# A change to a kernel

A Trainium2 kernel in raw Bass. Each change is traced through the code before it is run; then its result is given, and at the end why.

## The inputs

From the reference program:

~~~python
D_MODEL = 2048
BATCH = 1
SEQ = 256
DEPTH = 2
CHUNK = 64
N_A = DEPTH // 2
N_B = DEPTH - N_A
CONV_WIDTH = 31
SB_HEADS = 16
SB_HEAD_DIM = D_MODEL // SB_HEADS
Q_BLOCK = 128
PEER_HEADS = 8
N_KEYS = 128
N_EXPERTS = N_KEYS * N_KEYS
PEER_TOPK = 16
D_QUERY = 256
D_QHALF = D_QUERY // 2
TOKEN_BLOCK = 128
ALPHA = (2.0 * DEPTH) ** 0.25
DEEPNORM_BETA = (8.0 * DEPTH) ** -0.25
LN_EPS = 1e-5
kernel_name = "yoco_conformer_stickbreaking_peer"
_drawn_inputs = setup_inputs
def setup_inputs(seed: int = 0) -> dict:
    key = jax.random.key(seed)
    ks = jax.random.split(key, 20)
    D = D_MODEL
    f32 = jnp.float32
    nrm = lambda k, shape, scale: jax.random.normal(k, shape, f32) * scale
    return {
        "x": jax.random.normal(ks[0], (BATCH, SEQ, D), f32),
        "conv_w_in": nrm(ks[1], (N_A, D, 2 * D), D ** -0.5),
        "conv_b_in": nrm(ks[2], (N_A, 2 * D), 0.02),
        "conv_w_dw": nrm(ks[3], (N_A, CONV_WIDTH, 1, D), CONV_WIDTH ** -0.5),
        "conv_b_dw": nrm(ks[4], (N_A, D), 0.02),
        "conv_ln_g": 1.0 + nrm(ks[5], (N_A, D), 0.02),
        "conv_ln_b": nrm(ks[6], (N_A, D), 0.02),
        "conv_w_out": nrm(ks[7], (N_A, D, D), D ** -0.5 * DEEPNORM_BETA),
        "conv_b_out": nrm(ks[8], (N_A, D), 0.02),
        "attn_w_kv": jnp.concatenate([
            nrm(ks[9], (D, D), D ** -0.5),
            nrm(ks[10], (D, D), D ** -0.5 * DEEPNORM_BETA)], axis=1),
        "attn_w_q": nrm(ks[11], (N_B, D, D), D ** -0.5),
        "attn_w_o": nrm(ks[12], (N_B, D, D), D ** -0.5 * DEEPNORM_BETA),
        "peer_w_q": nrm(ks[13], (DEPTH, D, PEER_HEADS * D_QUERY), D ** -0.5),
        "peer_sub_keys": nrm(ks[14], (DEPTH, PEER_HEADS, 2, N_KEYS, D_QHALF), D_QHALF ** -0.5),
        "peer_u": nrm(ks[15], (DEPTH, N_EXPERTS, D), D ** -0.5),
        "peer_v": nrm(ks[16], (DEPTH, N_EXPERTS, D), DEEPNORM_BETA),
        "ln_g": 1.0 + nrm(ks[17], (DEPTH, 2, D), 0.02),
        "ln_b": nrm(ks[18], (DEPTH, 2, D), 0.02),
    }
def setup_inputs(seed=0):
    import zlib
    import numpy as np
    out = dict(_drawn_inputs(seed))
    spreads = {}
    factors = {}
    for name, (base, spread) in spreads.items():
        noise = np.random.default_rng([zlib.crc32(name.encode()), seed]).standard_normal(out[name].shape)
        drawn = base * np.exp(spread * noise) if base else spread * noise
        out[name] = __import__('jax').numpy.asarray(drawn.astype(out[name].dtype))
    for name, factor in factors.items():
        out[name] = (out[name] * factor).astype(out[name].dtype)
    return out
~~~

## The kernel

This version passes the check below. Parts that the changes do not touch are left out, as marked.

~~~python
from contextlib import ExitStack
import concourse.bass as bass
from concourse import mybir
F32 = mybir.dt.float32
F32R = mybir.dt.float32r
U32 = mybir.dt.uint32
ALU = mybir.AluOpType
ACT = mybir.ActivationFunctionType
AX_X = mybir.AxisListType.X
P = 128
LN_EPS = 1e-5
# ... lines 12 to 17 stand in the diff
FIRST_ADDS = 16
LN_STEPS = 13
LN_HEAD = 9
HEAD_STEPS = 31
PART_LOGITS = 1
PART_INDEX = 15
PART_STEPS = 18
PILOT = 4
# ... lines 26 to 28 left out
def build(nc, x, conv_w_in, conv_b_in, conv_w_dw, conv_b_dw, conv_ln_g, conv_ln_b, conv_w_out, conv_b_out,
          attn_w_kv, attn_w_q, attn_w_o, peer_w_q, peer_sub_keys, peer_u, peer_v, ln_g, ln_b, out):
    _, S, D = x.shape
    KC = D // P
    TB = S // P
    W = conv_w_dw.shape[1]
    PAD = W - 1
    HEADS = D // P
    LAYERS, PH, _, NKEY, DQ = peer_sub_keys.shape
    HC = PH * 2
# ... lines 39 to 44 stand in the diff
    ALPHA = (2.0 * LAYERS) ** 0.25
    SCALE = float(P) ** -0.5
    def head_at(h):
        return HEAD_STEPS * h + (PART_STEPS if h >= EARLY_HEADS else 0)
    def part_at(tb, half):
        n = 2 * tb + half
        return HEAD_STEPS * (PH if n else EARLY_HEADS) + PART_STEPS * n
    Q = D // 512
    PANELS = 8
    assert TB == 2 and KC == 16 and Q == 4 and NKEY == P and DQ == P and HC == KC
# ... lines 55 to 63 left out
    with ExitStack() as ctx:
        def sb(name, shape, dt=F32):
            return ctx.enter_context(nc.sbuf_tensor(name, shape, dt))
        def sem(name):
            return ctx.enter_context(nc.semaphore(name))
        ps = ctx.enter_context(nc.psum_tensor("ps", [P, 8, 512], F32))
        x_tok = sb("x_tok", [P, TB, D])
        ln_rows_at = nc.sbuf_base
        ln_rows = sb("ln_rows", [P, 2, D])
        x_chan_at = nc.sbuf_base
# ... lines 74 to 78 left out
        ident = sb("ident", [P, P])
# ... lines 80 to 84 left out
        NB_IN = 2 * KC
# ... lines 86 to 91 left out
        index = sb("index", [P, TB, SLOTS], U32)
# ... lines 93 to 96 left out
        coef = sb("coef", [P, TB, SLOTS])
# ... lines 98 to 101 left out
        by_slot = sb("by_slot", [P, TB, 3, P])
        row_e = nc.alloc_sbuf_tensor_at("row_e", [P, TB, 2, SLOTS], F32, offset=vec_at)
        x_hi = nc.alloc_sbuf_tensor_at("x_hi", [P, KC, S], F32R, offset=x_chan_at)
        x_lo = nc.alloc_sbuf_tensor_at("x_lo", [P, KC, S], F32R, offset=work_at + 4 * 12288)
        conv_lo = nc.alloc_sbuf_tensor_at("conv_lo", [P, KC, S], F32R, offset=work_at + 4 * 4096)
        o_hi = nc.alloc_sbuf_tensor_at("o_hi", [P, KC, S], F32R, offset=work_at)
        o_lo = nc.alloc_sbuf_tensor_at("o_lo", [P, KC, S], F32R, offset=work_at + 4 * 8192)
        w_hi = nc.alloc_sbuf_tensor_at("w_hi", [P, 2, D], F32R, offset=ring_at + 4 * 2 * 2 * D)
        w_lo = nc.alloc_sbuf_tensor_at("w_lo", [P, 2, D], F32R, offset=ring_at + 4 * 3 * 2 * D)
        mix = [nc.alloc_sbuf_tensor_at("mix0", [P, NKEY, P], F32, offset=work_at),
               nc.alloc_sbuf_tensor_at("mix1", [P, NKEY, P], F32, offset=ring_at)]
# ... lines 113 to 118 stand in the diff
            n = 1
            for d in shape:
                n *= d
            v = work[:, at:at + n]
            if len(shape) == 2:
                return v.rearrange("p (a b) -> p a b", a=shape[0])
            if len(shape) == 3:
                return v.rearrange("p (a b c) -> p a b c", a=shape[0], b=shape[1])
            return v
        conv = view(0, KC, S)
# ... lines 129 to 139 left out
        pool_prod = view(14960, 3, S)
        pool_tap = view(15740, W + 1)
        vec_raw = view(10500, P)
        taps_raw = view(10700, 4, P)
        bias_row = view(11300, D)
        q_now = view(0, 8, S)
        key_s = view(2048, TB, HC, TOPK)
        key_i = view(2560, TB, HC, TOPK).bitcast(U32)
        key_f = view(3072, HC, TOPK)
        best_s = view(3328, TB, PH, TOPK)
# ... lines 150 to 155 stand in the diff
        hot = view(16384, SLOTS, TOPK)
        sk_raw = view(16384, HC, P)
        sk_t = view(8704, HC, P)
        k_t = view(0, HEADS, S)
        v_tok = view(4096, TB, D)
        q_t = view(8192, HEADS, S)
        AW = S + P
        att = view(16384, 5, AW)
        soft = view(16384 + 5 * AW, 3, AW)
# ... lines 165 to 167 left out
        panel = [sem(f"panel{i}") for i in range(RING)]
        u_row = [sem(f"u_row{i}") for i in range(U_RING)]
# ... lines 170 to 191 left out
        sk_ready, sk_taken = sem("sk_ready"), sem("sk_taken")
        score_ready = sem("score_ready")
        score_taken = sem("score_taken")
        route = [sem(f"route{i}") for i in range(LAYERS)]
# ... lines 196 to 201 stand in the diff
        hot_made, hot_ready = sem("hot_made"), sem("hot_ready")
        mix_ready, mix_taken = sem("mix_ready"), sem("mix_taken")
        x_scaled, dense_sum = sem("x_scaled"), sem("dense_sum")
        act_tick = sem("act_tick")
# ... lines 206 to 215 left out
        def landed(n):
            if n < P_OUT:
                return n // RING + 1
            return P_OUT // RING + (n - P_OUT) // 2 + 1
        def raw_half(u):
            slot, m = (u // 2) % 2, u % 2
            if any(u in r for r in TOKEN_MAJOR):
                return panel_tok(slot)[:, m, :]
            return panel_chan(slot)[:, :, m * P:(m + 1) * P]
        def half_as(buf, u):
            v = buf[:, u % 2, :]
            return v if any(u in r for r in TOKEN_MAJOR) else v.rearrange("p (c n) -> p c n", c=KC)
        def buffer_free(u):
# ... lines 229 to 234 stand in the diff
            return more_add[:, k - 4, :]
        def dense_bank(tb, q):
            return Q + (Q // 2) * tb + q - Q // 2
        def wait_shifted(eng, k):
            if k < KC // 2:
                eng.wait_ge(shifted, k + 1)
            elif k % 4 == 0:
# ... lines 242 to 244 left out
        block = ctx.enter_context(nc.Block())
        @block.sync
        def _(sp):
            for tb in range(TB):
                sp.dma_start(x_tok[:, tb, :], x[0, tb * P:(tb + 1) * P, :]).then_inc(x_loaded, 16)
            def by_columns(w):
                return w.rearrange("(c p) n -> p c n", p=P)
            def load_chan(w, n, col):
                sp.dma_start(panel_chan(n % RING), by_columns(w)[:, :, col:col + 256]).then_inc(panel[n % RING], 16)
# ... lines 254 to 262 left out
            for i, w in enumerate((conv_b_dw, conv_ln_g, conv_ln_b)):
                at = NB_IN + i * KC
                sp.dma_start(vec_raw[at:at + KC, :], w.rearrange("l (r p) -> (l r) p", p=P)).then_inc(vec_loaded, 16)
            taps_by_row = conv_w_dw.rearrange("l w o (c p) -> (l w o c) p", p=P)
            RT = W * KC // 4
# ... lines 268 to 274 left out
            with sp.Fori(1, 2 * PANELS // RING) as i:
                for s in range(RING):
                    sp.wait_ge(proj, 2 * RING * i + (2 * s - 2 * RING + (2 if s % 2 else 3)))
# ... lines 278 to 294 left out
            def load_v(layer):
# ... lines 296 to 298 left out
                with sp.Fori(0, full) as i:
                    for k in range(D_RING):
                        sp.wait_ge(d_used, i * D_RING + (layer * NKEY + k + 1))
                        sp.dma_start(all_v[:, k, :], rows[bass.ds(i * (D_RING * P) + k * P, P), HALF:D]).then_inc(v_all[k], 16)
                sp.wait_ge(mix_taken, 2 + BATCHES * TB * (layer + 1))
# ... lines 304 to 328 left out
            for tb in range(TB):
                for half in range(2):
                    sp.wait_ge(ln_steps[3], LN_STEPS * tb + LN_HEAD + 2 * half + 2)
                    cols = slice(half * (D // 2), (half + 1) * (D // 2))
                    sp.dma_start(out[0, tb * P:(tb + 1) * P, cols], x_tok[:, tb, cols]).then_inc(stored, 16)
            sp.wait_ge(stored, 16 * TB * 2)
        @block.gpsimd
        def _(pool):
# ... lines 337 to 339 left out
            pool.iota(iota_i, pattern=[[1, P]], base=0, channel_multiplier=0).then_inc(consts, 1)
# ... lines 341 to 349 left out
            pool.tensor_scalar(alpha_ident[:, :], ident[:, :], ALPHA, None, ALU.mult).then_inc(consts, 1)
            STEPS = 2 * W - 1
            pool.sem_inc(pool_free, 1)
# ... lines 353 to 355 left out
            def convolve(first, last):
                with pool.Fori(first, last) as i:
                    pool.wait_ge(glu_done, i * 4 + 5)
                    pool.sem_inc(pool_tick, 1)
                    pool.wait_ge(pool_fed, i * 2 + 2)
                    pool.sem_inc(pool_tick, 1)
                    pool.wait_ge(pool_steps, i * STEPS + STEPS)
                    pool.sem_inc(pool_tick, 1)
                    pool.tensor_scalar(pool_sum, pool_pad[:, 0:S], pool_tap[:, 0:1], pool_tap[:, W:W + 1],
                                       ALU.mult, ALU.add).then_inc(pool_steps, 1)
# ... lines 366 to 372 left out
                    pool.sem_inc(pool_tick, 1)
# ... lines 374 to 388 left out
            for layer in range(LAYERS):
# ... lines 390 to 392 left out
                for tb in range(TB):
                    if tb == 0:
                        pool.wait_ge(w_split, U_WQ[layer] + HALVES)
                    for part in range(2):
                        pool.wait_ge(route[layer], part_at(tb, part) + PART_INDEX)
                        groups = GROUPS // 2
                        base = (layer * TB + tb) * GROUPS + part * groups
                        copied = layer * (TB * GROUPS + SLOTS // 3 + 1) + tb * GROUPS + part * groups
                        def gather(first, last, opening):
                            with pool.Fori(first, last) as i:
                                for half in range(2):
                                    pool.tensor_copy(index_now[:, half, :],
                                                     index[:, tb, bass.ds(i * (2 * U_RING) + (part * (SLOTS // 2) + half * U_RING), U_RING)]) \
                                        .then_inc(index_copied, 1)
                                    pool.wait_ge(index_copied, i * 2 + (copied + half + 1))
                                    pool.sem_inc(pool_tick, 1)
# ... lines 409 to 415 stand in the diff
                                            bass.IndirectOffsetOnAxis(ap=index_now[:, half, s:s + 1], axis=0)).then_inc(u_row[s], 16)
                        if tb == 0 and part == 0:
                            gather(0, 1, True)
                            gather(1, groups // 2, False)
# ... lines 420 to 422 left out
                copied = layer * (TB * GROUPS + SLOTS // per + 1) + TB * GROUPS
                def gather_adds(half, first_slot, count, copies, n):
                    pool.tensor_copy(index_add[:, half, :, 0:count], index_v[:, :, first_slot]).then_inc(index_copied, 1)
                    pool.wait_ge(index_copied, copies)
                    pool.sem_inc(pool_tick, 1)
# ... lines 428 to 433 stand in the diff
                with pool.Fori(0, SLOTS // (2 * per)) as i:
                    for half in range(2):
                        gather_adds(half, bass.ds(i * (2 * per) + half * per, per), per, i * 2 + (copied + half + 1),
                                    i * (2 * G_RING) + (layer * TILES + half * G_RING + 1))
                rest = SLOTS // per * per
                gather_adds(0, slice(rest, SLOTS), SLOTS - rest, copied + SLOTS // per + 1, layer * TILES + TB * rest + 1)
# ... lines 440 to 445 stand in the diff
                        pe.wait_ge(x_loaded, 16 * TB)
                    for j in range(KC // 4):
                        if n:
                            pe.wait_ge(ln_steps[n - 1], LN_STEPS * tb + LN_HEAD + j + 1)
                        for c in range(4):
                            mm = pe.transpose(ps[:, Q * tb + j, c * P:(c + 1) * P],
                                              x_tok[:, tb, (4 * j + c) * P:(4 * j + c + 1) * P], ident[:, :])
                        mm.then_inc(xt_ready, 1)
# ... lines 454 to 456 left out
            def multiply_chan(u, j):
                for k in range(KC):
                    for t, (w, xx) in enumerate(passes(k, u, x_hi, x_lo, slice(0, P), slice(0, S))):
                        mm = pe.matmul(ps[:, j, 0:S], w, xx, start=(k == 0 and t == 0), stop=(k == KC - 1 and t == 2))
                mm.then_inc(proj, 1)
# ... lines 462 to 467 left out
            def split_tok(u0, hi, lo, ready, add):
                def multiply(k, tb):
                    for q in range(Q):
                        if k == KC - 1 and q:
                            mm.then_inc(bank_sum, 1)
                        for t, (w, xx) in enumerate(passes(k, u0 + k, hi, lo, None, slice(tb * P, (tb + 1) * P))):
                            mm = pe.matmul(ps[:, Q * tb + q, :], xx, w[:, q * 512:(q + 1) * 512],
                                           start=(not add and k == 0 and t == 0), stop=(k == KC - 1 and t == 2),
                                           skip_group_check=True)
                    return mm
                for k in range(KC):
                    pe.wait_ge(w_split, u0 + k + 1)
                    ready(k)
                    mm = multiply(k, 0)
                    if k < KC - 2:
                        multiply(k, 1).then_inc(proj, 1)
                mm.then_inc(first_sum, 1)
# ... lines 485 to 494 left out
            pe.transpose(ps[:, 6, 0:nv], vec_raw[0:nv, :], ident[0:nv, 0:nv]).then_inc(vec_t, 1)
            RT = W * KC // 4
            for r in range(4):
                mm = pe.transpose(ps[:, 7, r * RT:(r + 1) * RT], taps_raw[0:RT, r, :], ident[0:RT, 0:RT])
            mm.then_inc(vec_t, 1)
            def hidden(first, last):
                with pe.Fori(first, last) as i:
                    for pair in range(2):
                        for m in range(2):
                            bank = 2 * pair + m
                            pe.wait_ge(glu_done, i * 4 + (bank + 1))
                            for kind in range(2):
# ... lines 507 to 509 left out
                                for k in range(KC):
                                    mm = pe.matmul(ps[:, bank, kind * S:(kind + 1) * S], panel_chan(s)[:, k, m * P:(m + 1) * P],
                                                   x_chan[:, k, :], start=(k == 0), stop=(k == KC - 1))
                                mm.then_inc(proj, 1)
# ... lines 514 to 517 left out
            for k in range(PILOT):
                mm = pe.matmul(ps[:, 7, 0:S], pilot_ones, conv[:, k, :], start=(k == 0), stop=(k == PILOT - 1))
            mm.then_inc(ch_stat, 1)
# ... lines 521 to 530 left out
            for n, k in enumerate(CONV_ORDER):
                wait_shifted(pe, k)
                mm = pe.matmul(ps[:, 7, 0:S], mean_ones, conv[:, k, :], start=(n == 0), stop=(n == KC - 1), skip_group_check=True)
                if n == KC - 1:
                    mm.then_inc(ch_stat, 1)
                pe.wait_ge(squared, n + 1)
                mm = pe.matmul(ps[:, 6, 0:S], mean_ones, squares[:, k, :], start=(n == 0), stop=(n == KC - 1), skip_group_check=True)
            mm.then_inc(ch_stat, 1)
# ... lines 539 to 543 left out
            def peer(layer):
                turn_x(1 + 2 * layer)
                pe.wait_ge(sk_loaded, 16 * (layer + 1))
                for j in range(HC // 4):
                    pe.wait_ge(x_split, 16 * layer + j + 1)
                    for c in range(4):
                        mm = pe.transpose(ps[:, j, c * P:(c + 1) * P], sk_raw[:, 4 * j + c, :], ident[:, :])
                    mm.then_inc(sk_ready, 1)
                pe.wait_ge(x_split, 16 * layer + 8)
                pe.wait_ge(sk_taken, 4 * (layer + 1))
                with pe.Fori(0, PANELS // RING) as i:
                    for s in range(RING):
# ... lines 556 to 560 left out
                        for m in range(2):
                            j = 2 * s + m
                            pe.wait_ge(chunk_taken, i * 8 + (8 + 48 * layer + j + 1))
                            for tb in range(TB):
                                mm = pe.matmul(ps[:, j, S + tb * P:S + (tb + 1) * P], q_now[:, j, tb * P:(tb + 1) * P],
                                               sk_t[:, bass.ds(i * 8 + j, 1), :].rearrange("p a b -> p (a b)"),
                                               start=True, stop=True)
                            mm.then_inc(score_ready, 1)
                pe.wait_ge(score_taken, 8 + HC * (layer + 1))
# ... lines 570 to 593 stand in the diff
                                  start=True, stop=True, skip_group_check=True)
                def weigh(row, tile):
                    for tb in range(TB):
                        for q in range(Q // 2, Q):
                            mm = pe.matmul(ps[:, dense_bank(tb, q), :], mix[tb][:, row, :], tile[:, q * 512 - HALF:(q + 1) * 512 - HALF],
                                           start=False, stop=True, skip_group_check=True)
                    return mm
                full = NKEY // D_RING - 1
                pe.wait_ge(mix_taken, 2 + BATCHES * TB * (layer + 1))
# ... lines 603 to 606 left out
                for k in range(D_RING):
                    pe.wait_ge(v_last[k % 2], (2 * layer + k // 2 + 1) * 16)
                    mm = weigh(full * D_RING + k, last_v[:, k % 2, :]).then_inc(d_used, 1)
# ... lines 610 to 616 left out
            for t in range(-2, HEADS + 3):
# ... lines 618 to 634 left out
                if 0 <= t - 3:
# ... lines 636 to 642 left out
                    pe.matmul(ps[:, b, P:S], v_tok[:, 1, h * P:(h + 1) * P], att[:, h % 5, S:AW],
                              start=False, stop=True, skip_group_check=True).then_inc(o_ready, 1)
                if 0 <= t - 1 < HEADS:
# ... lines 646 to 651 left out
                    pe.matmul(ps[:, b, P:S], ones[:, :], soft[:, h % 3, S:AW], start=False, stop=True, skip_group_check=True)
                    pe.matmul(ps[:, b, S:AW], tri[:, :], soft[:, h % 3, S:AW], start=True, stop=True,
                              skip_group_check=True).then_inc(rest_ready, 1)
            for b in range(6):
                if b == 4:
                    pe.wait_ge(o_split, HEADS)
                residual(b // Q, b % Q)
            split_tok(U_O, o_hi, o_lo, lambda k: None, True)
            peer(1)
        @block.scalar
# ... lines 662 to 667 stand in the diff
                    tb, j = b // Q, b % Q
                    act.wait_ge(xt_ready, 8 * n + b + 1)
                    to = x_hi if n else x_chan
                    act.activation(to[:, 4 * j:4 * j + 4, tb * P:(tb + 1) * P],
                                   ps[:, b, :].rearrange("p (a b) -> p a b", a=4), ACT.Copy).then_inc(xt_taken, 1)
# ... lines 673 to 678 left out
            def round_half(u):
# ... lines 680 to 683 left out
                act.activation(half_as(w_hi, u), raw_half(u), ACT.Copy).then_inc(w_rounded, 1)
            def exp_of(layer, tb, half):
                act.wait_ge(route[layer], part_at(tb, half) + PART_LOGITS)
                part = logits[:, half * (PH // 2):(half + 1) * (PH // 2), :]
                act.activation(part, part, ACT.Exp).then_inc(route_exp, 1)
            take_x(0)
            act.wait_ge(vec_t, 1)
            act.activation(vec[:, :], ps[:, 6, 0:NB_IN + 3 * KC], ACT.Copy).then_inc(vec_taken, 1)
            act.wait_ge(vec_t, 2)
            act.activation(taps[:, :], ps[:, 7, 0:W * KC], ACT.Copy).then_inc(vec_taken, 1)
            act.wait_ge(vec_taken, 2)
            with act.Fori(0, KC // 4) as i:
                for b in range(4):
                    act.wait_ge(proj, i * 8 + (2 * b + 2))
                    act.sem_inc(act_tick, 1)
                    act.wait_ge(glu_done, i * 4 + (b + 3))
                    act.sem_inc(act_tick, 1)
                    act.activation(sig[:, b % 2, :], ps[:, b, S:2 * S], ACT.Sigmoid,
                                   bias=vec[:, bass.ds(i * 4 + (KC + b), 1)]).then_inc(sig_ready, 1)
# ... lines 703 to 715 left out
            def swish(k):
# ... lines 717 to 720 left out
                act.activation(x_hi[:, k, :], conv[:, k, :], ACT.Copy).then_inc(ch_act, 1)
# ... lines 722 to 727 left out
            def peer(layer):
# ... lines 729 to 733 left out
                for j in range(4):
                    act.wait_ge(sk_ready, 4 * layer + j + 1)
                    act.activation(sk_t[:, 4 * j:4 * j + 4, :], ps[:, j, :].rearrange("p (a b) -> p a b", a=4),
                                   ACT.Copy).then_inc(sk_taken, 1)
                for c in range(0, HC, 2):
                    for m in range(c, c + 2):
# ... lines 740 to 742 left out
                        act.activation(q_now[:, m % 8, :], ps[:, m % 8, 0:S], ACT.Copy).then_inc(chunk_taken, 1)
                        if m + 2 < HALVES:
                            round_half(U_WQ[layer] + m + 2)
                    for m in range(c, c + 2):
                        act.wait_ge(score_ready, HC * layer + m + 1)
                        act.activation(score[:, :, m * NKEY:(m + 1) * NKEY],
                                       ps[:, m % 8, S:2 * S].rearrange("p (t k) -> p t k", t=TB), ACT.Copy).then_inc(score_taken, 1)
                    if c == 2 * EARLY_HEADS:
# ... lines 751 to 760 stand in the diff
                    act.wait_ge(mix_ready, i * 2 + (at + b + 1))
                    act.activation(mix[tb][:, :, bass.ds(i * (2 * BATCH) + b * BATCH, BATCH)],
                                   ps[:, b, :].rearrange("p (k a) -> p a k", k=BATCH), ACT.Copy).then_inc(mix_taken, 1)
                def weigh_hot(tb, i, b):
                    for k in range(BATCH):
# ... lines 766 to 785 stand in the diff
                with act.Fori(0, BATCHES // 2) as i:
                    for b in range(2):
                        act.wait_ge(hot_made, i * 4 + (made + 2 * b + 2))
                        weigh_hot(1, i, b)
# ... lines 790 to 798 left out
            for u in range(U_K + 2, U_Q + 2):
                round_half(u)
                c = u - 2
                if c < U_V:
                    act.wait_ge(proj, IN_HALVES + c + 1)
                    act.activation(k_t[:, c - U_K, :], ps[:, c % 8, 0:S], ACT.Copy).then_inc(chunk_taken, 1)
                elif c == U_Q - 1:
                    act.wait_ge(first_sum, 2)
                    for b in range(8):
                        if b == Q:
                            act.wait_ge(proj, 2 * P_Q)
                        act.activation(v_tok[:, b // Q, (b % Q) * 512:(b % Q + 1) * 512], ps[:, b, :], ACT.Copy).then_inc(v_taken, 1)
            act.preload_act_table_set("natural_log_exp_and_others")
            for t in range(-1, HEADS + 3):
                if t + 3 < HEADS + 2:
                    round_half(U_Q + t + 3)
                if t + 1 < HEADS:
                    h = t + 1
                    act.wait_ge(proj, IN_HALVES + U_Q + h + 1)
                    act.activation(q_t[:, h, :], ps[:, 6 + h % 2, 0:S], ACT.Copy, scale=SCALE).then_inc(chunk_taken, 1)
# ... lines 819 to 822 left out
                if 0 <= t - 3:
                    h = t - 3
                    act.wait_ge(o_ready, h + 1)
                    act.activation(o_hi[:, h, :], ps[:, 4 + h % 2, 0:S], ACT.Copy).then_inc(o_copied, 1)
# ... lines 827 to 832 left out
                if t + 1 < HEADS:
# ... lines 834 to 836 left out
                        act.wait_ge(o_ready, h - 4)
                    act.activation(att[:, h % 5, :], ps[:, h % 2, 0:AW], ACT.Copy).then_inc(z_copied, 1)
            for u in range(2, HALVES):
                round_half(U_O + u)
# ... lines 841 to 847 stand in the diff
            dve.wait_ge(vec_taken, 2)
            taps_by = taps[:, :].rearrange("p (w c) -> p w c", c=KC)
            STEPS = W + 1
            def convolve(first, last):
                with dve.Fori(first, last) as i:
                    def gated(b, to):
                        dve.wait_ge(sig_ready, i * 4 + (b + 1))
                        dve.scalar_tensor_tensor(out=to, in0=ps[:, b, 0:S], scalar=vec[:, bass.ds(i * 4 + b, 1)],
                                                 in1=sig[:, b % 2, :], op0=ALU.add, op1=ALU.mult).then_inc(glu_done, 1)
# ... lines 857 to 860 left out
                    dve.tensor_copy(pool_tap[:, W:], vec[:, bass.ds(i * 4 + NB_IN, 1)]).then_inc(pool_fed, 1)
                    for b in range(1, 4):
                        e = b % 2
                        at = b * STEPS
                        dve.wait_ge(conv_steps, i * (3 * STEPS) + at)
# ... lines 866 to 868 left out
                        dve.wait_ge(conv_steps, i * (3 * STEPS) + (at + 1))
                        dve.wait_ge(glu_done, i * 4 + (4 + b + 1))
                        dve.tensor_scalar(acc_c[:, e, :], hpad[:, e, 0:S], tap_c[:, e, 0:1],
                                          vec[:, bass.ds(i * 4 + (NB_IN + b), 1)], ALU.mult, ALU.add).then_inc(conv_steps, 1)
                        for w in range(1, W):
                            dve.wait_ge(conv_steps, i * (3 * STEPS) + (at + 1 + w))
                            to = acc_c[:, e, :] if w < W - 1 else conv[:, bass.ds(i * 4 + b, 1), :].rearrange("p a b -> p (a b)")
                            dve.scalar_tensor_tensor(out=to, in0=hpad[:, e, w:w + S], scalar=tap_c[:, e, w:w + 1],
                                                     in1=acc_c[:, e, :], op0=ALU.mult, op1=ALU.add).then_inc(conv_steps, 1)
                        if first:
                            dve.wait_ge(conv_steps, i * (3 * STEPS) + (at + STEPS))
# ... lines 880 to 894 left out
            dve.tensor_tensor(out=ch_msq, in0=ch_mean, in1=ch_mean, op=ALU.mult).then_inc(ch_steps, 1)
# ... lines 896 to 902 left out
            def divide(q):
                dve.wait_ge(ch_steps, CH_DIVIDED[q] - 1)
                c = conv[:, 4 * q:4 * q + 4, :]
                dve.tensor_tensor(out=c, in0=c, in1=ch_rstd[:, 0:1, :].to_broadcast([P, 4, S]), op=ALU.mult).then_inc(ch_steps, 1)
# ... lines 907 to 934 left out
            def norm(n, tb, wait_bank):
# ... lines 936 to 942 left out
                at = LN_STEPS * tb
# ... lines 944 to 968 left out
            def top16(values, indices, table, rows, at, done):
# ... lines 970 to 977 left out
                dve.wait_ge(done, at + 3 * rows)
                for r in range(rows):
                    dve.max(values(r)[:, 8:16], table(r)).then_inc(done, 1)
                dve.wait_ge(done, at + 4 * rows)
                for r in range(rows):
                    dve.max_index(indices(r)[:, 8:16], values(r)[:, 8:16], table(r)).then_inc(done, 1)
                dve.wait_ge(done, at + 5 * rows)
            def route_head(layer, h):
                done = route[layer]
                at = head_at(h)
# ... lines 988 to 994 left out
                dve.wait_ge(done, at + 21)
                top16(lambda r: best_s[:, r, h, :], lambda r: best_j[:, r, h, :], lambda r: pair_s[:, r, :], TB, at + 21, done)
            def route_part(layer, tb, half):
                done = route[layer]
                at = part_at(tb, half)
# ... lines 1000 to 1007 left out
                dve.wait_ge(done, at + 3)
# ... lines 1009 to 1012 left out
                dve.wait_ge(done, at + 6)
# ... lines 1014 to 1016 left out
                for c in range(2):
                    dve.tensor_tensor(out=hot_s, in0=row_f[:, c, slots].unsqueeze(2).to_broadcast([P, HS, TOPK]),
                                      in1=iota_f[:, 0:TOPK].unsqueeze(1).to_broadcast([P, HS, TOPK]), op=ALU.is_equal).then_inc(done, 1)
                    dve.wait_ge(done, at + 7 + 3 * c)
                    dve.tensor_tensor(out=hot_hk, in0=hot_hk, in1=keys[:, :, c, :].unsqueeze(2).to_broadcast([P, HH, TOPK, TOPK]),
                                      op=ALU.mult).then_inc(done, 1)
                    dve.wait_ge(done, at + 8 + 3 * c)
                    dve.tensor_reduce(row_e[:, tb, c, slots], hot_s, AX_X, ALU.add).then_inc(done, 1)
                    dve.wait_ge(done, at + 9 + 3 * c)
                dve.scalar_tensor_tensor(out=row_f[:, 0, slots], in0=row_e[:, tb, 0, slots], scalar=float(NKEY), in1=row_e[:, tb, 1, slots],
                                         op0=ALU.mult, op1=ALU.add).then_inc(done, 1)
                dve.wait_ge(done, at + 13)
                dve.tensor_scalar(index[:, tb, slots], row_f[:, 0, slots], float(layer * NEXP), None, ALU.add).then_inc(done, 1)
                dve.tensor_scalar(index_v[:, tb, slots], row_f[:, 0, slots], 2.0, float(2 * layer * NEXP), ALU.mult, ALU.add).then_inc(done, 1)
                dve.wait_ge(route_exp, 2 * TB * layer + 2 * tb + half + 1)
                dve.tensor_reduce(gsum[:, 0, heads], logits[:, heads, :], AX_X, ALU.add).then_inc(done, 1)
                dve.wait_ge(done, at + 16)
                dve.reciprocal(gsum[:, 1, heads], gsum[:, 0, heads]).then_inc(done, 1)
                dve.wait_ge(done, at + 17)
                dve.tensor_tensor(out=gate[:, tb, slots].rearrange("p (h k) -> p h k", k=TOPK), in0=logits[:, heads, :],
                                  in1=gsum[:, 1, heads].unsqueeze(2).to_broadcast([P, HH, TOPK]), op=ALU.mult).then_inc(done, 1)
                dve.wait_ge(done, at + 18)
# ... lines 1039 to 1045 left out
            def peer(layer):
                def sublayer_sum(tb, q):
                    if q < Q - 1:
                        dve.wait_ge(bank_sum, ((Q - 1) * TB) * 2 * layer + (Q - 1) * tb + q + 1)
# ... lines 1050 to 1053 left out
                def mixer_sum(tb, q):
                    if q == 0:
                        dve.wait_ge(g_used, G_RING + (layer + 1) * TILES - 1 + tb)
                    if q == Q // 2:
                        dve.wait_ge(d_used, D_RING + (layer + 1) * NKEY)
                for tb in range(TB):
                    norm(2 * layer, tb, lambda q: sublayer_sum(tb, q))
                x_low(1 + 2 * layer)
                def dot(tb, s, landed_at, slot):
# ... lines 1063 to 1076 stand in the diff
                def add(k, tb, n, slot):
                    dve.wait_ge(g_row[k], n[0])
                    dve.wait_ge(g_used, n[1])
                    dve.scalar_tensor_tensor(out=x_tok[:, tb, 0:HALF], in0=add_tile(k), scalar=coef[:, tb, slot], in1=x_tok[:, tb, 0:HALF],
                                             op0=ALU.mult, op1=ALU.add).then_inc(g_used, 1)
                def masks(tb, b):
                    if layer or tb or b:
                        dve.wait_ge(mix_ready, (layer * TB + tb) * BATCHES + b - 1)
                    for c, hot_c in enumerate((hot_1, hot_2)):
                        dve.tensor_tensor(out=hot_c[:, b % 2, :, :], in0=iota_f[:, :].unsqueeze(1).to_broadcast([P, BATCH, P]),
                                          in1=by_slot[:, tb, c, b * BATCH:(b + 1) * BATCH].unsqueeze(2).to_broadcast([P, BATCH, P]),
                                          op=ALU.is_equal).then_inc(hot_made, 1)
                for h in range(PH):
# ... lines 1090 to 1104 stand in the diff
                for b in range(BATCHES):
# ... lines 1106 to 1111 stand in the diff
                uses = [-(-(TILES - k) // G_RING) for k in range(G_RING)]
                dve.wait_ge(slot_taken, layer * TB + 2)
                dve.wait_ge(x_scaled, (layer + 1) * TB)
                for b in range(BATCHES):
                    masks(1, b)
                    if b % 2:
                        n = b // 2
                        add(n % G_RING, n % TB, ((layer * uses[n % G_RING] + n // G_RING + 1) * 16, G_RING + layer * TILES + n - 1),
                            slice(n // TB, n // TB + 1))
# ... lines 1121 to 1134 left out
            for t in range(-1, HEADS + 3):
# ... lines 1136 to 1142 left out
                if 0 <= t < HEADS:
# ... lines 1144 to 1148 left out
                    dve.scalar_tensor_tensor(out=soft[:, h % 3, :], in0=z, scalar=-1.0, in1=z,
                                             op0=ALU.mult, op1=ALU.max).then_inc(z_abs, 1)
                if 0 <= t - 1 < HEADS:
# ... lines 1152 to 1158 left out
                    dve.tensor_tensor(out=diagonal, in0=diagonal, in1=causal[:, :].unsqueeze(1).to_broadcast([P, 2, P]),
                                      op=ALU.mult).then_inc(z_soft, 1)
                if 0 <= t - 2 < HEADS:
# ... lines 1162 to 1164 left out
                    dve.scalar_tensor_tensor(out=diagonal, in0=diagonal, scalar=1.0,
                                             in1=causal[:, :].unsqueeze(1).to_broadcast([P, 2, P]),
                                             op0=ALU.min, op1=ALU.mult).then_inc(att_masked, 1)
# ... lines 1168 to 1191 left out
~~~

## The check

Each version is built for the chip and then run in the instruction-level simulator with its race detector on. The run must end, and the outputs must be finite and agree with the reference within bounds. A version can fail by a data race, a semaphore race, a deadlock, NaN or inf, wrong values, a read of memory that it has not written, or a refusal by the build. The simulator fills memory that was never written with NaN and refuses most reads of bytes that still belong to an earlier tile.

## Change 1, to the kernel above

~~~diff
--- before.py
+++ after.py
@@ -12,6 +12,7 @@
 TOPK = 16
 RING = 4
 U_RING = 8
+TURNED = (3, 7)
 G_RING = 6
 D_RING = 4
 BATCH = 4
@@ -39,6 +40,8 @@
     NEXP = peer_u.shape[1]
     SLOTS = PH * TOPK
     GROUPS = SLOTS // U_RING
+    DOTTED = [s for s in range(U_RING) if s not in TURNED]
+    NT, ND = len(TURNED), len(DOTTED)
     HALF = D // 2
     TILES = TB * SLOTS
     BATCHES = P // BATCH
@@ -113,6 +116,7 @@
         hot_1 = nc.alloc_sbuf_tensor_at("hot_1", [P, 2, BATCH, P], F32, offset=x_chan_at)
         hot_2 = nc.alloc_sbuf_tensor_at("hot_2", [P, 2, BATCH, P], F32, offset=x_chan_at + 4 * 1024)
         more_add = nc.alloc_sbuf_tensor_at("more_add", [P, 2, HALF], F32, offset=x_chan_at + 4 * 2048)
+        x_dot = nc.alloc_sbuf_tensor_at("x_dot", [P, KC, P], F32, offset=x_chan_at + 4 * 2048)
         last_v = nc.alloc_sbuf_tensor_at("last_v", [P, 2, HALF], F32, offset=x_chan_at)
         all_v = nc.alloc_sbuf_tensor_at("all_v", [P, D_RING, HALF], F32, offset=ln_rows_at)
         def view(at, *shape):
@@ -150,6 +154,7 @@
         best_j = view(3584, TB, PH, TOPK).bitcast(U32)
         score = view(4096, TB, HC * NKEY)
         pair_s = view(8192, TB, TOPK * TOPK)
+        u_chan = view(18432, 2, KC // 2, P)
         mean_ones = view(19500, P)
         pilot_ones = view(19700, P)
         iota_i = view(19900, P).bitcast(mybir.dt.int32)
@@ -196,6 +201,9 @@
         route_exp = sem("route_exp")
         index_copied, pool_tick = sem("index_copied"), sem("pool_tick")
         u_used = sem("u_used")
+        dot_x_turned, dot_x_taken = sem("dot_x_turned"), sem("dot_x_taken")
+        u_turned, u_taken = sem("u_turned"), sem("u_taken")
+        h_steps, h_taken = sem("h_steps"), sem("h_taken")
         g_used, d_used = sem("g_used"), sem("d_used")
         gelu_done, coef_done = sem("gelu_done"), sem("coef_done")
         slot_ready, slot_taken = sem("slot_ready"), sem("slot_taken")
@@ -229,6 +237,8 @@
             return max(IN_HALVES, IN_HALVES + u - 1)
         def u_tile(s):
             return ring[:, s // 2, (s % 2) * D:(s % 2 + 1) * D]
+        def turned_banks(h):
+            return ps[:, Q + 2 * h:Q + 2 * h + 2, :].rearrange("p a (b c) -> p (a b) c", c=P)
         def add_tile(k):
             if k < 4:
                 return work[:, 16384 + k * HALF:16384 + (k + 1) * HALF]
@@ -409,7 +419,10 @@
                                     for s in range(U_RING):
                                         if opening and half == 0 and s == RING:
                                             pool.wait_ge(proj, 2 * (P_WQ[layer] + PANELS))
-                                        pool.wait_ge(u_used, i * (2 * U_RING) + ((base + half) * U_RING + s + 1))
+                                        if s in TURNED:
+                                            pool.wait_ge(u_turned, i * (4 * NT) + ((base + half) * (2 * NT) + 2 * TURNED.index(s) + 2))
+                                        else:
+                                            pool.wait_ge(u_used, i * (2 * ND) + ((base + half) * ND + DOTTED.index(s) + 1))
                                         pool.sem_inc(pool_tick, 1)
                                         pool.indirect_dma_start(
                                             u_tile(s), None, u_tab,
@@ -428,6 +441,8 @@
                     for k in range(TB * count):
                         pool.wait_ge(g_used, n + k)
                         pool.sem_inc(pool_tick, 1)
+                        if k == 2:
+                            pool.wait_ge(h_steps, 2 + 2 * NT * GROUPS * TB * (layer + 1))
                         pool.indirect_dma_start(
                             add_tile(k), None, v_tab,
                             bass.IndirectOffsetOnAxis(ap=index_add[:, half, k % TB, k // TB:k // TB + 1], axis=0)).then_inc(g_row[k], 16)
@@ -440,6 +455,8 @@
         @block.tensor
         def _(pe):
             pe.sem_inc(d_used, D_RING)
+            pe.sem_inc(u_turned, 2 * NT)
+            pe.sem_inc(h_steps, 2)
             def turn_x(n):
                 for tb in range(TB):
                     if n == 0 and tb == 0:
@@ -570,24 +587,59 @@
                 def turn_slots(tb):
                     pe.wait_ge(route[layer], part_at(tb, 1) + PART_INDEX)
                     n = layer * TB + tb
-                    if n:
-                        pe.wait_ge(slot_taken, n)
+                    pe.wait_ge(mix_taken, 2 + BATCHES * n)
                     for c in range(2):
-                        pe.transpose(ps[:, 2, c * P:(c + 1) * P], row_e[:, tb, c, :], ident[:, :])
+                        pe.transpose(ps[:, 0, c * P:(c + 1) * P], row_e[:, tb, c, :], ident[:, :])
                     pe.wait_ge(coef_done, n + 1)
-                    pe.transpose(ps[:, 2, 2 * P:3 * P], coef[:, tb, :], ident[:, :]).then_inc(slot_ready, 1)
-                def mix_slots(tb):
+                    pe.transpose(ps[:, 0, 2 * P:3 * P], coef[:, tb, :], ident[:, :]).then_inc(slot_ready, 1)
+                def mix_pair(tb, i):
                     at = (layer * TB + tb) * BATCHES
-                    with pe.Fori(0, BATCHES // 2) as i:
-                        for b in range(2):
-                            pe.wait_ge(hot_ready, i * 2 + (at + b + 1))
-                            pe.wait_ge(mix_taken, i * 2 + (at + b + 1))
-                            for k in range(BATCH):
-                                mm = pe.matmul(ps[:, b, k * P:(k + 1) * P], hot_2[:, b, k, :], hot_1[:, b, k, :], start=True, stop=True)
-                            mm.then_inc(mix_ready, 1)
-                for tb in range(TB):
-                    turn_slots(tb)
-                    mix_slots(tb)
+                    for b in range(2):
+                        pe.wait_ge(hot_ready, i * 2 + (at + b + 1))
+                        pe.wait_ge(mix_taken, i * 2 + (at + b + 1))
+                        for k in range(BATCH):
+                            mm = pe.matmul(ps[:, b, k * P:(k + 1) * P], hot_2[:, b, k, :], hot_1[:, b, k, :], start=True, stop=True)
+                        mm.then_inc(mix_ready, 1)
+                def turn_dot_x(tb):
+                    for h in range(2):
+                        for c in range(KC // 2):
+                            k = h * (KC // 2) + c
+                            mm = pe.transpose(turned_banks(h)[:, c, :], x_tok[:, tb, k * P:(k + 1) * P], ident[:, :])
+                        mm.then_inc(dot_x_turned, 1)
+                    pe.wait_ge(dot_x_taken, 2 * (layer * TB + tb + 1))
+                def turned_dots(tb, i):
+                    base = (layer * TB + tb) * GROUPS
+                    for e, s in enumerate(TURNED):
+                        n = base * NT + e
+                        pe.wait_ge(u_row[s], i * 16 + (base + 1) * 16)
+                        for h in range(2):
+                            pe.wait_ge(u_taken, i * (2 * NT) + (2 * n + h + 1))
+                            for c in range(KC // 2):
+                                k = h * (KC // 2) + c
+                                mm = pe.transpose(turned_banks(h)[:, c, :], u_tile(s)[:, k * P:(k + 1) * P], ident[:, :])
+                            mm.then_inc(u_turned, 1)
+                        pe.wait_ge(h_taken, i * NT + (n + 1))
+                        for h in range(2):
+                            pe.wait_ge(u_taken, i * (2 * NT) + (2 * n + h + 3))
+                            for c in range(KC // 2):
+                                mm = pe.matmul(ps[:, 2 + e, 0:P], u_chan[:, h, c, :], x_dot[:, h * (KC // 2) + c, :],
+                                               start=(h == 0 and c == 0), stop=(h == 1 and c == KC // 2 - 1), skip_group_check=True)
+                            mm.then_inc(h_steps, 1)
+                turn_dot_x(0)
+                with pe.Fori(0, GROUPS) as i:
+                    turned_dots(0, i)
+                turn_dot_x(1)
+                turned_dots(1, 0)
+                turn_slots(0)
+                turned_dots(1, 1)
+                with pe.Fori(0, GROUPS - 2) as i:
+                    mix_pair(0, i)
+                    turned_dots(1, i + 2)
+                with pe.Fori(GROUPS - 2, BATCHES // 2) as i:
+                    mix_pair(0, i)
+                turn_slots(1)
+                with pe.Fori(0, BATCHES // 2) as i:
+                    mix_pair(1, i)
                 for tb in range(TB):
                     for q in range(Q // 2, Q):
                         pe.matmul(ps[:, dense_bank(tb, q), :], alpha_ident[:, :], x_tok[:, tb, q * 512:(q + 1) * 512],
@@ -662,6 +714,7 @@
         def _(act):
             act.sem_inc(chunk_taken, 8)
             act.sem_inc(mix_taken, 2)
+            act.sem_inc(u_taken, 2)
             act.sem_inc(score_taken, 8)
             def take_x(n):
                 for b in range(8):
@@ -751,10 +804,11 @@
                         exp_of(layer, 0, 0)
                 def take_slots(tb):
                     n = layer * TB + tb
-                    act.wait_ge(u_used, U_RING + (n + 1) * SLOTS)
+                    act.wait_ge(u_used, ND * (1 + (n + 1) * GROUPS))
+                    act.wait_ge(h_taken, NT * (1 + (n + 1) * GROUPS))
                     act.activation(coef[:, tb, :], coef[:, tb, :], ACT.Gelu).then_inc(gelu_done, 1)
                     act.wait_ge(slot_ready, n + 1)
-                    act.activation(by_slot[:, tb, :, :], ps[:, 2, 0:3 * P].rearrange("p (a b) -> p a b", a=3), ACT.Copy) \
+                    act.activation(by_slot[:, tb, :, :], ps[:, 0, 0:3 * P].rearrange("p (a b) -> p a b", a=3), ACT.Copy) \
                        .then_inc(slot_taken, 1)
                 def take_mix(tb, i, b):
                     at = (layer * TB + tb) * BATCHES
@@ -766,20 +820,46 @@
                         last = act.activation(hot_1[:, b, k, :], hot_1[:, b, k, :], ACT.Copy,
                                               scale=by_slot[:, tb, 2, bass.ds(i * (2 * BATCH) + (b * BATCH + k), 1)])
                     last.then_inc(hot_ready, 1)
+                def take_dot_x(tb):
+                    for h in range(2):
+                        act.wait_ge(dot_x_turned, 2 * (layer * TB + tb) + h + 1)
+                        act.activation(x_dot[:, h * (KC // 2):(h + 1) * (KC // 2), :], turned_banks(h), ACT.Copy).then_inc(dot_x_taken, 1)
+                def take_turned(tb, i):
+                    for e in range(NT):
+                        n = (layer * TB + tb) * GROUPS * NT + e
+                        for h in range(2):
+                            act.wait_ge(u_turned, i * (2 * NT) + (2 * NT + 2 * n + h + 1))
+                            act.sem_inc(act_tick, 1)
+                            act.wait_ge(h_steps, i * (2 * NT) + (2 * n + h + 1))
+                            act.sem_inc(act_tick, 1)
+                            act.activation(u_chan[:, h, :, :], turned_banks(h), ACT.Copy).then_inc(u_taken, 1)
+                take_dot_x(0)
                 exp_of(layer, 0, 1)
-                for half in range(2):
-                    exp_of(layer, 1, half)
+                with act.Fori(0, GROUPS // 2) as i:
+                    take_turned(0, i)
+                exp_of(layer, 1, 0)
+                with act.Fori(GROUPS // 2, GROUPS) as i:
+                    take_turned(0, i)
+                exp_of(layer, 1, 1)
                 act.wait_ge(route[layer], part_at(1, 1) + PART_STEPS)
+                take_dot_x(1)
+                take_turned(1, 0)
                 take_slots(0)
                 act.wait_ge(slot_taken, layer * TB + 1)
+                take_turned(1, 1)
                 made = layer * TB * 2 * BATCHES
-                with act.Fori(0, BATCHES // 2) as i:
+                def weigh_pair(i):
                     for b in range(2):
                         act.wait_ge(hot_made, i * 4 + (made + 2 * b + 2))
                         weigh_hot(0, i, b)
                         if b:
                             take_mix(0, i, 0)
                     take_mix(0, i, 1)
+                with act.Fori(0, GROUPS - 2) as i:
+                    weigh_pair(i)
+                    take_turned(1, i + 2)
+                with act.Fori(GROUPS - 2, BATCHES // 2) as i:
+                    weigh_pair(i)
                 take_slots(1)
                 act.wait_ge(slot_taken, layer * TB + 2)
                 made = (layer * TB + 1) * 2 * BATCHES
@@ -841,7 +921,8 @@
             peer(1)
         @block.vector
         def _(dve):
-            dve.sem_inc(u_used, U_RING)
+            dve.sem_inc(u_used, ND)
+            dve.sem_inc(h_taken, NT)
             dve.sem_inc(g_used, G_RING)
             dve.sem_inc(glu_done, 4)
             dve.memset(hpad[:, :, 0:PAD], 0.0).then_inc(conv_steps, W + 1)
@@ -1063,14 +1144,29 @@
                     dve.wait_ge(u_row[s], landed_at)
                     dve.scalar_tensor_tensor(out=u_tile(s), in0=u_tile(s), scalar=1.0, in1=x_tok[:, tb, :],
                                              op0=ALU.mult, op1=ALU.mult, accum_out=coef[:, tb, slot]).then_inc(u_used, 1)
+                def take_dot(tb, e, steps, slot):
+                    dve.wait_ge(h_steps, steps)
+                    block = ps[:, 2 + e, 0:P]
+                    dve.scalar_tensor_tensor(out=block, in0=block, scalar=1.0, in1=ident[:, :],
+                                             op0=ALU.mult, op1=ALU.mult, accum_out=coef[:, tb, slot]).then_inc(h_taken, 1)
                 def dots(tb, first, last):
                     base = (layer * TB + tb) * GROUPS
                     with dve.Fori(first, last) as i:
                         for s in range(U_RING):
-                            dot(tb, s, i * 16 + (base + 1) * 16, bass.ds(i * U_RING + s, 1))
-                def opening_dots(first, last):
+                            if s in TURNED:
+                                e = TURNED.index(s)
+                                take_dot(tb, e, i * (2 * NT) + (2 * ((base - 1) * NT + e) + 4), bass.ds(i * U_RING + s - U_RING, 1))
+                            else:
+                                dot(tb, s, i * 16 + (base + 1) * 16, bass.ds(i * U_RING + s, 1))
+                def last_dot(tb, e):
+                    s = TURNED[e]
+                    take_dot(tb, e, 2 * (((layer * TB + tb + 1) * GROUPS - 1) * NT + e) + 4, slice(SLOTS - U_RING + s, SLOTS - U_RING + s + 1))
+                def opening_dots(tb, first, last):
                     for s in range(first, last):
-                        dot(0, s, (layer * TB * GROUPS + 1) * 16, slice(s, s + 1))
+                        if s not in TURNED:
+                            dot(tb, s, ((layer * TB + tb) * GROUPS + 1) * 16, slice(s, s + 1))
+                        elif tb:
+                            last_dot(tb - 1, TURNED.index(s))
                 def weights(tb):
                     dve.wait_ge(gelu_done, layer * TB + tb + 1)
                     dve.tensor_tensor(out=coef[:, tb, :], in0=coef[:, tb, :], in1=gate[:, tb, :], op=ALU.mult).then_inc(coef_done, 1)
@@ -1090,15 +1186,15 @@
                     if h == EARLY_HEADS:
                         route_part(layer, 0, 0)
                     if h == PH - 1:
-                        opening_dots(0, RING)
+                        opening_dots(0, 0, RING)
                     route_head(layer, h)
                 route_part(layer, 0, 1)
-                opening_dots(RING, U_RING)
+                opening_dots(0, RING, U_RING)
                 dots(0, 1, GROUPS // 2)
                 route_part(layer, 1, 0)
                 dots(0, GROUPS // 2, GROUPS)
                 route_part(layer, 1, 1)
-                dots(1, 0, 1)
+                opening_dots(1, 0, U_RING)
                 weights(0)
                 dots(1, 1, 2)
                 dve.wait_ge(slot_taken, layer * TB + 1)
@@ -1106,6 +1202,8 @@
                     masks(0, b)
                     if b < 28 and b % 2:
                         dots(1, 2 + b // 2, 3 + b // 2)
+                for e in range(NT):
+                    last_dot(1, e)
                 weights(1)
                 for tb in range(TB):
                     dve.tensor_scalar(x_tok[:, tb, 0:HALF], x_tok[:, tb, 0:HALF], ALPHA, None, ALU.mult).then_inc(x_scaled, 1)
~~~

### Trace

1. Hunks in order.
 - Constants: `TURNED = (3, 7)`, so DOTTED = 0,1,2,4,5,6, NT=2, ND=6. GROUPS=16, BATCHES=32.
 - `x_dot`: 2048 words at word 2048 of the x_chan area, over `more_add` and the second half of `x_hi`.
 - `u_chan`: view 18432, 2·8·128 = 2048 words.
 - Six semaphores. `turned_banks(h)`: banks 4-5 or 6-7.
 - Pool: gather waits split into `u_turned` and `u_used`; an `h_steps` wait at k==2 in `gather_adds`.
 - PE: credits; `turn_slots` moved from bank 2 to bank 0 with a `mix_taken` wait; `mix_pair`, `turn_dot_x`, `turned_dots`; new loop order.
 - ACT: credit; `take_slots` thresholds and bank; `take_dot_x`, `take_turned`; new order.
 - DVE: credits; `take_dot` on banks 2 and 3; `dots`, `last_dot`, `opening_dots`; new order.

2. Arithmetic of the new product. `u_chan[:, h, c, :]` holds channels by u-token and `x_dot` holds channels by token. The 16 matmuls sum u·x over 2048 channels into `ps[:, 2 + e, 0:P]`. Only the first has start, at h=0, c=0. The diagonal is each token's dot, and the multiply by `ident` with `accum_out` sums it into `coef`. All operands are fp32. Between the h=0 and h=1 matmuls nothing else writes bank 2+e, so no zero region is cleared midway. The value is right.

3. Legality of the new operands. The DVE op has one PSUM input (`block`) and one SBUF input (`ident`), with an fp32 PSUM output. The Trainium skill's PSUM page allows one PSUM tensor input and 4-byte writes. Each transpose target is 128 columns inside one bank. ACT reads 1024 contiguous fp32 columns over two banks into [P, 8, 128]; shapes match.

4. `u_turned`. It starts at 4 and rises 4 per group. Pool for group g, index e waits 4g+2e+2. The previous use (g-1, e) finishes at 4+4(g-1)+2e+2, the same number. For g=0, e=1 it needs 4: the credit. The Fori step is two groups, `4 * NT` = 8: correct. ACT waits 4+2n+h+1, which is exactly transpose h of item n. The loop stride `2 * NT` = 4 equals two items of two halves.

5. `u_used`. It starts at 6 and rises 6 per group. Pool waits 6g+index+1, matching 6+6(g-1)+index+1. DVE takes DOTTED in ascending order, both in `opening_dots` and `dots`. `take_slots(0)` in layer 0 needs 6·17 = 102 = 6+96. Whether an omitted line also waits on `u_used` by the old count cannot be read; no printed one does.

6. `u_taken` and `h_steps`. `u_taken` starts at 2. A transpose of item n, half h waits 2n+h+1, meaning item n-1's half was copied out (2+2(n-1)+h+1). The matmul waits 2n+h+3, its own copy. ACT waits `h_steps` at 2n+h+1: item n-1's matmuls on that half have read `u_chan`. For n=0 the credits suffice. Banks 4-7 and `u_chan` are therefore handed over both ways.

7. `h_taken` and banks 2, 3. It starts at 2. The matmul of n waits n+1, so item n-2 (same bank) was taken: 2+(n-2)+1. DVE waits 2n+4 = 2+2n+2. In `dots`, trip i takes group i-1: `i * (2 * NT) + (2 * ((base - 1) * NT + e) + 4)`. With base 0, i=1, e=0 it is 4: item 0. The slot `i * U_RING + s - U_RING` is 3 for i=1, s=3. The last group goes to `last_dot`, slots 123 and 127, threshold for n=30 being 64. All agree, and no PSUM bank is shared by two engines at once.

8. `x_dot` against `x_hi`. Could ACT overwrite `x_hi` while query matmuls still read it? PE issues `turn_dot_x(0)` after the projections, and the skill's TensorE page says matmuls complete in program order. ACT waits `dot_x_turned`. For tb=1, `turn_dot_x(1)` follows all of tb 0's matmuls, so the same signal covers the old `x_dot` reads and banks 4-7. Before item transposes PE waits `dot_x_taken` = 2(n+1). Closed. Banks 4-7 held scores earlier, covered by `pe.wait_ge(score_taken, 8 + HC * (layer + 1))`.

9. Add tiles. `add_tile(2)` and `add_tile(3)` are words 18432-20480, exactly `u_chan`; tiles 4 and 5 are `more_add`, exactly `x_dot`. Does a gather land there early? At k==2 Pool waits 2+128(layer+1), the full `h_steps` count of a layer: 2 layers' blocks × 16 groups × 2 items × 2 steps gives 128. Tiles 3-5 follow in Pool order. The remainder call has k=0..3 and keeps the wait. Tiles 0 and 1 overlap only `hot`. `hot` ends at 18432, so routing for later parts does not meet `u_chan`; `mean_ones`, `pilot_ones` and `iota_i` belong to the convolution and setup. `soft` reaches 19456, but its PE readers precede the transposes ACT waits for.

10. Bank 0 for slots. `turn_slots(0)` waits `mix_taken` ≥ 2+32·n: every earlier batch copied. `mix_pair(0, 0)` later overwrites bank 0 after `hot_ready`, which ACT raises only after its own wait on `slot_taken`. For tb=1, n=1 needs 34, all batches of tb 0. Closed.

11. Deadlock, tb 0. ACT runs `take_turned(0, 0..7)` before `exp_of(layer, 1, 0)`. Group 7 on PE needs group 6 taken; DVE `dots(0, 1, 8)` takes groups 0..6 before `route_part(layer, 1, 0)`. Group 15 needs group 14, taken in `dots(0, 8, 16)` before `route_part(layer, 1, 1)`. Pool part 1 depends on route (0,1), which is earlier. No cycle.

12. Deadlock, crossing to tb 1. PE `turned_dots(1, 0)` has n=32 and waits `h_taken` 33: `last_dot(0, 0)`, inside `opening_dots(1, ...)`, gives 2+31. That precedes `weights(0)`. ACT does `take_turned(1, 0)`, then `take_slots(0)` needing `h_taken` 34. `coef_done` follows, then PE turns slots. DVE's `dots(1, 1, 2)` needs only group 0's products, before its `slot_taken` wait. It advances.

13. Interleaved loop. At i=0 PE runs `mix_pair(0, 0)` and then group 2, which needs group 1 taken; DVE takes it in `dots(1, 2, 3)` after `masks(0, 1)`, needing PE's earlier `turned_dots(1, 1)`. Middle i=6: pair 6 needs masks 12 and 13; group 8 needs group 7 taken at b=13. Last, i=13: group 15 needs group 14, taken at b=27 by `dots(1, 15, 16)`. Masks b=28..31 need only mixes; ACT and PE finish pairs 14 and 15. `last_dot(1, e)` then feeds `weights(1)`, and ACT's `take_slots(1)` needs 66 = 2+64. No cycle.

14. `mix1` over the ring: written after `take_slots(1)`, whose two waits cover all DVE dots and, through `h_taken`, all PE reads of tiles 3 and 7. Dense accumulation into banks 4-7 is issued after PE's last `u_taken` wait. `x_tok` is scaled only after `weights(1)`, later than both `turn_dot_x` reads.

15. Forecast: no fault was found in the printed lines. The riskiest access is the gather into tiles 2-5 over `u_chan` and `x_dot`, closed by `pool.wait_ge(h_steps, 2 + 2 * NT * GROUPS * TB * (layer + 1))`. Residual risk lies in omitted waits on `u_used` and the semaphore total. It should pass.

Verdict before the run: it passes the check (chance of passing: 87 in 100).

### Result

The version passed the check. It also gave the right result on a Trainium2 chip.

## Why change 1 passed

A near version failed with a data race:

~~~text
PsumBankConflict: PSUM bank conflict (core 0): DVE READ(ps) and the earlier PE WRITE(ps) both use PSUM bank 3, partitions 0-31, and nothing orders them: the earlier instruction is PE instruction #1905 and engine DVE is only synchronized with PE instructions through #1881.
Prior Instruction I-4136 :  PE Matmult out=[dt.float32@ps_set+1664:[[4096, 128], [1, 128]]] in=[dt.float32@x_dot_62_set+896:[[2048, 128], [1, 128]], dt.float32@work_set+19328:[[20480, 128], [1, 128]]] start_tensor_calc=False stop_tensor_calc=False tile_size=(128, 128) tile_position=(0, 0)  update:S[h_steps]++1
[cut]
~~~

From that version to this one (the hunks that bear on the fault; 2 others are left out):

~~~diff
--- before.py
+++ after.py
@@ -624,5 +623,5 @@
                             pe.wait_ge(u_taken, i * (2 * NT) + (2 * n + h + 3))
                             for c in range(KC // 2):
-                                mm = pe.matmul(ps[:, 3, e * P:(e + 1) * P], u_chan[:, h, c, :], x_dot[:, h * (KC // 2) + c, :],
+                                mm = pe.matmul(ps[:, 2 + e, 0:P], u_chan[:, h, c, :], x_dot[:, h * (KC // 2) + c, :],
                                                start=(h == 0 and c == 0), stop=(h == 1 and c == KC // 2 - 1), skip_group_check=True)
                             mm.then_inc(h_steps, 1)
@@ -1148,5 +1147,5 @@
                 def take_dot(tb, e, steps, slot):
                     dve.wait_ge(h_steps, steps)
-                    block = ps[:, 3, e * P:(e + 1) * P]
+                    block = ps[:, 2 + e, 0:P]
                     dve.scalar_tensor_tensor(out=block, in0=block, scalar=1.0, in1=ident[:, :],
                                              op0=ALU.mult, op1=ALU.mult, accum_out=coef[:, tb, slot]).then_inc(h_taken, 1)
~~~

Banks 2 and 3 are the closest hazard: PE writes a 128-column product there while DVE reduces the previous one. The PSUM page of the Trainium skill says two engines on one bank and 32-partition quadrant at once collide, even on disjoint columns.

The handshake only looks two items back. PE's `pe.wait_ge(h_taken, i * NT + (n + 1))` equals 2 + (n-2) + 1, so it proves that item n-2 was taken, not item n-1. With `ps[:, 2 + e, 0:P]`, items n-1 and n lie in different banks, and item n-2 is the previous user of item n's bank. In the other direction, DVE waits for `h_steps` of 2n + 4, which is item n finished.

The near version used `ps[:, 3, e * P:(e + 1) * P]`: disjoint columns of one bank, under the same wait. The message's output offset 1664 is 3·512 + 128, so bank 3, e=1. Inputs `x_dot` +896 and `work` 19328 = 18432 + 896 are h=0, c=7, the last matmul of that half. From #1881 to #1905 is 24 instructions, which fits 16 transposes plus 8 matmuls after the end of e=0. The DVE read is therefore likely `take_dot` of e=0, unordered with e=1's matmuls.

The trace in hindsight. The forecast was right. Step 7 decided it: the wait covers item n-2 "(same bank)", and items alternate between banks 2 and 3.

Step 9 is false in "Tiles 0 and 1 overlap only `hot`": words 16384 to 18432 also hold `sk_raw` (2048 words), `att` (1920) and the first 128 words of `soft`. In the same step "2 layers' blocks" should be the TB = 2 token blocks of one layer; 2·16·2·2 = 128 stands.

Steps 5 and 15 left omitted `u_used` waits open, and step 15 also the semaphore total; the pass settles both for this kernel, and the chip run gave the right result.

To carry over. When a PE-to-VectorE handoff lets PE run one item ahead, check that neighbouring items lie in different PSUM banks or different 32-partition quadrants; disjoint columns of one bank and quadrant are not enough.
